# A change to a kernel

A Trainium2 kernel in Tile. Each change is traced through the code before it is run; then its result is given, and at the end why.

## The inputs

From the reference program:

~~~python
D_MODEL = 1024
BATCH = 1
SEQ = 2048
DEPTH = 1
CHUNK = 64
LRU_WIDTH = 512
LRU_HEADS = 8
LRU_HEAD_DIM = LRU_WIDTH // LRU_HEADS
LRU_CONV_WIDTH = 4
LRU_C = 8.0
GMLP_WIDTH = 512
GMLP_GROUPS = 4
GMLP_GROUP_DIM = GMLP_WIDTH // GMLP_GROUPS
GMLP_BLOCK = 128
MIX_WIDTH = LRU_WIDTH + GMLP_WIDTH
IN_COLS = 2 * LRU_WIDTH + 2 * GMLP_WIDTH
D_FF = 3 * D_MODEL
FFN_CONV_WIDTH = 3
N_MOD = 6
EPS = 1e-6
kernel_name = "hybrid_rglru_gmlp_convffn_block"
_first_inputs = setup_inputs
_narrow_inputs = setup_inputs
~~~

The reference program's inputs, by name, type and shape:

~~~text
x: float32 [1, 2048, 1024]
c: float32 [1, 1024]
w_ada: float32 [1, 1024, 6144]
b_ada: float32 [1, 6144]
g_mix_pre: float32 [1, 1024]
g_mix_post: float32 [1, 1024]
w_in: float32 [1, 1024, 2048]
conv_w: float32 [1, 4, 512]
conv_b: float32 [1, 512]
w_rgate: float32 [1, 8, 64, 64]
b_rgate: float32 [1, 8, 64]
w_igate: float32 [1, 8, 64, 64]
b_igate: float32 [1, 8, 64]
lru_a: float32 [1, 512]
v_norm_g: float32 [1, 512]
v_norm_b: float32 [1, 512]
w_spatial: float32 [1, 4, 128, 128]
b_spatial: float32 [1, 4, 128]
g_lru_out: float32 [1, 512]
g_gmlp_out: float32 [1, 512]
w_out: float32 [1, 1024, 1024]
g_ffn_pre: float32 [1, 1024]
g_ffn_post: float32 [1, 1024]
w_up: float32 [1, 1024, 6144]
ffn_conv_w: float32 [1, 3, 6144]
ffn_conv_b: float32 [1, 6144]
w_down: float32 [1, 3072, 1024]
~~~

## The kernel

This version passes the check below. Lines that stand in the diff are not repeated here, as marked.

~~~python
from contextlib import ExitStack
import numpy as np
import concourse.bass as bass
# ... lines 4 to 9 stand in the diff
ALU = mybir.AluOpType
P = 128
D = 1024
SEQ = 2048
ND = D // P
TC = 512
NC = SEQ // TC
FT = 1024
NFC = SEQ // FT
NF = 24
GRP = 4
NG = NF // GRP
EPS = 1e-6
_COLS = [("c", 8), ("b_ada", 48), ("g_mix_pre", 8), ("g_mix_post", 8), ("conv_w", 16), ("conv_b", 4),
         ("b_rgate", 4), ("b_igate", 4), ("lru_a", 4), ("g_lru_out", 4), ("g_gmlp_out", 4),
         ("g_ffn_pre", 8), ("g_ffn_post", 8), ("ffn_conv_w", 144), ("ffn_conv_b", 48)]
_OFF = {}
_n = 0
for _k, _w in _COLS:
    _OFF[_k] = _n
    _n += _w
NCOL = _n
@with_exitstack
def block_kernel(ctx: ExitStack, tc: tile.TileContext, xt, cols, rows, wada, win_s, win_v, wgate, wsp, wout, wup, wdown, out):
    nc = tc.nc
    const = ctx.enter_context(tc.tile_pool(name="const", bufs=1))
    hp = ctx.enter_context(tc.tile_pool(name="hp", bufs=16))
    wp = ctx.enter_context(tc.tile_pool(name="wp", bufs=3))
# ... lines 38 to 44 stand in the diff
    def t4(name):
        return tp.tile([P, 2, 512], F32, tag="t4", name=name)
    def y4(name):
        return tp.tile([P, 2, 512], F32R, tag="t4", name=name)
    def h4(name):
        return hp.tile([P, 2, 512], F32R, tag="h", name=name)
    def psum(name):
# ... lines 52 to 57 stand in the diff
        o = _OFF[name] + j
        return prm[:, o:o + 1]
# ... lines 60 to 111 stand in the diff
        pe.matmul(out=out, lhsT=wh, rhs=ml, start=False, stop=False)
        pe.matmul(out=out, lhsT=wl, rhs=mh, start=False, stop=last)
    def mm3x2(outs, w, ms, first, last):
        (wh, wl) = w
        for o, (mh, ml) in zip(outs, ms):
            pe.matmul(out=o, lhsT=wh, rhs=mh, start=first, stop=False)
# ... lines 118 to 232 stand in the diff
            for k2 in range(2):
                k = 2 * kp + k2
                for t in range(4):
                    o = pv[t // 2][:, t % 2]
                    hs, ls = ks(hi, k)[:, t * P:(t + 1) * P], ks(lo, k)[:, t * P:(t + 1) * P]
# ... lines 238 to 247 stand in the diff
            for b in range(2):
                t = 2 * j + b
                vec.bn_stats(out=st[:, t], in_=v[:, b])
                vec.bn_aggr(out=ag[:, t], in_=st[:, t])
            V.append(v)
        vec.tensor_scalar(out=rv, in0=ag[:, :, 1], scalar1=EPS, scalar2=None, op0=ALU.add)
        pool.tensor_tensor(out=rv, in0=rv, in1=mhalf, op=ALU.pow)
        for j in range(2):
            v = V[j]
# ... lines 257 to 327 stand in the diff
                    vec.scalar_tensor_tensor(out=t, in0=t, scalar=col(gname, 2 * j + b), in1=r, op0=ALU.mult, op1=ALU.mult)
                mk = y4 if c == NC - 1 else h4
# ... lines 330 to 387 stand in the diff
    def f_tile(name):
        return tp.tile([P, FT], F32, tag="t4", name=name)
    def up_block(C, blk):
        wh, wl = weight(wup[blk], [P, 8, P], f"wup{C}_{blk}")
        pt = ps.tile([P, FT], F32, tag="ps", name=f"up{C}_{blk}")
        outs = [pt[:, 0:512], pt[:, 512:1024]]
        for k in range(8):
            mm3x2(outs, (wh[:, k], wl[:, k]), [(ks(hh[0], k), ks(hh[1], k)) for hh in h2[C]], k == 0, k == 7)
        a = f_tile(f"a{C}_{blk}")
        w = [col("ffn_conv_w", t * 48 + blk) for t in range(3)]
        act.activation(out=a, in_=pt, func=AF.Identity, scale=w[2], bias=col("ffn_conv_b", blk))
        for t, s in ((1, 1), (0, 2)):
            vec.scalar_tensor_tensor(out=a[:, s:], in0=pt[:, :FT - s], scalar=w[t], in1=a[:, s:], op0=ALU.mult, op1=ALU.add)
        if C == 0:
            vec.tensor_copy(out=ftails[:, blk], in_=pt[:, FT - 2:FT])
        else:
            for t, s in ((1, 1), (0, 2)):
                vec.scalar_tensor_tensor(out=a[:, :s], in0=ftails[:, blk, 2 - s:], scalar=w[t], in1=a[:, :s], op0=ALU.mult, op1=ALU.add)
        return a
# ... lines 407 to 434 stand in the diff
            sa = None
            for d in range(ND):
                s = tp.tile([P, 512], F32, tag="t4", name=f"fs{C}{t}_{d}")
                act.activation(out=s, in_=acc[C][d][:, sl], func=AF.Square)
                if sa is None:
# ... lines 440 to 446 stand in the diff
                o = acc[C][d][:, sl]
# ... lines 448 to 466 stand in the diff
    x = a["x"][0]
    r = {}
    r["xt"] = x.reshape(NFC, FT, ND, P).transpose(0, 3, 2, 1)
    def cc(v):
        return np.asarray(v).reshape(-1, P).T
    parts = {"c": a["c"][0]}
    for k, _ in _COLS[1:]:
        parts[k] = a[k][0].reshape(-1)
# ... lines 475 to 481 stand in the diff
    g = np.zeros((2, 4, 2, 64, 2, 64), np.float32)
    for q, k in enumerate(("w_rgate", "w_igate")):
        wg = a[k][0].reshape(4, 2, 64, 64)
        for s in range(2):
            g[q, :, s, :, s, :] = wg[:, s]
    r["wgate"] = g.reshape(8, P, P).transpose(1, 0, 2)
    r["wsp"] = a["w_spatial"][0].transpose(2, 0, 1).reshape(P, 512)
    r["wout"] = a["w_out"][0].reshape(8, P, 8, P).transpose(2, 1, 0, 3)
    r["wup"] = a["w_up"][0].reshape(8, P, 48, P).transpose(2, 1, 0, 3)
    r["wdown"] = a["w_down"][0].reshape(NG, GRP, P, 4, 2, P).transpose(0, 3, 2, 4, 1, 5)
    return {k: np.ascontiguousarray(v) for k, v in r.items()}
_ARGS = ["xt", "cols", "rows", "wada", "win_s", "win_v", "wgate", "wsp", "wout", "wup", "wdown"]
def kernel(**inputs):
    import concourse.bacc as _bacc
    import concourse.tile as _tile
    from concourse import mybir as _mybir
    from concourse.bass_utils import run_bass_kernel_spmd as _run
    nc = _bacc.Bacc("TRN2", target_bir_lowering=False, num_devices=1)
    lay = _layout(inputs)
    arrays, args = {}, []
    for name in _ARGS:
        a = lay[name]
        arrays[f"in_{name}_dram"] = a
        args.append(nc.dram_tensor(f"in_{name}_dram", a.shape, _mybir.dt.from_np(a.dtype), kind="ExternalInput").ap())
    for i, (shape, dtype) in enumerate(_OUTS):
        dt = _mybir.dt.from_np(np.dtype(dtype))
        args.append(nc.dram_tensor(f"out_{i}_dram", shape, dt, kind="ExternalOutput").ap())
    with _tile.TileContext(nc) as tc:
        block_kernel(tc, *args)
    r = _run(nc, [arrays], core_ids=[0])
    got = r.results[0]["out_0_dram"]
    return np.ascontiguousarray(got.transpose(0, 3, 2, 1)).reshape(1, SEQ, D)
~~~

## The check

Each version is built for the chip and then run in the instruction-level simulator with its race detector on. The run must end, and the outputs must be finite and agree with the reference within bounds. A version can fail by a data race, a semaphore race, a deadlock, NaN or inf, wrong values, a read of memory that it has not written, or a refusal by the build. The simulator fills memory that was never written with NaN and refuses most reads of bytes that still belong to an earlier tile. Tile gives a tile its slot at its first write; tiles of one tag take their slots in the order in which the code first writes them, while other ready work may be reordered; a deadlock over slots is found when the kernel is built.

## Change 1, to the kernel above

~~~diff
--- before.py
+++ after.py
@@ -4,6 +4,7 @@
 import concourse.tile as tile
 from concourse import mybir
 from concourse._compat import with_exitstack
+from concourse.masks import make_identity
 F32 = mybir.dt.float32
 F32R = mybir.dt.float32r
 AF = mybir.ActivationFunctionType
@@ -38,7 +39,7 @@
     tp = ctx.enter_context(tc.tile_pool(name="tp", bufs=21))
     lp = ctx.enter_context(tc.tile_pool(name="lp", bufs=2))
     rp = ctx.enter_context(tc.tile_pool(name="rp", bufs=2))
-    sp = ctx.enter_context(tc.tile_pool(name="sp", bufs=4))
+    sp = ctx.enter_context(tc.tile_pool(name="sp", bufs=2))
     ps = ctx.enter_context(tc.tile_pool(name="ps", bufs=4, space=bass.MemoryType.PSUM))
     dram = ctx.enter_context(tc.tile_pool(name="dram", bufs=1, space=bass.MemoryType.DRAM))
     vec, act, pool, pe, sync = nc.vector, nc.scalar, nc.gpsimd, nc.tensor, nc.sync
@@ -52,6 +53,21 @@
         return ps.tile([P, 2, 512], F32, tag="ps", name=name)
     def bc2(ap):
         return ap.unsqueeze(1).broadcast_to([P, 2, 512])
+    def ks(ts, k):
+        return ts[k // 2][:, k % 2]
+    bg = []
+    def tick():
+        for g in list(bg):
+            try:
+                next(g)
+            except StopIteration:
+                bg.remove(g)
+    def drain():
+        while bg:
+            tick()
+    def wait(n):
+        for _ in range(n):
+            yield
     prm = const.tile([P, NCOL], F32, name="prm")
     sync.dma_start(out=prm, in_=cols)
     def col(name, j=0):
@@ -60,52 +76,37 @@
     def colr(name, j, n):
         o = _OFF[name] + j
         return prm[:, o:o + n]
-    ones1 = const.tile([P, 1], F32, name="ones1")
-    vec.memset(ones1, 1.0)
-    onesD = const.tile([P, P], F32, name="onesD")
-    vec.memset(onesD, 1.0 / D)
+    onesf = const.tile([P, P], F32, name="onesf")
+    vec.memset(onesf, 1.0 / D)
+    onesD = const.tile([P, P], F32R, name="onesD")
+    vec.tensor_copy(out=onesD, in_=onesf)
+    ident = const.tile([P, P], F32, name="ident")
+    make_identity(nc, ident)
     epst = const.tile([P, 1], F32, name="epst")
     vec.memset(epst, EPS)
     mhalf = const.tile([P, 4], F32, name="mhalf")
     pool.memset(mhalf, -0.5)
     x2d = dram.tile([NFC, P, ND, FT], F32, name="x2d")
-    def ada_load(pair, kb):
-        ts = []
-        for h in range(2):
-            t = lp.tile([P, 4, 256], F32, tag="ld", name=f"wada_{pair}_{kb}_{h}")
-            sync.dma_start(out=t, in_=wada[pair, kb, :, h])
-            ts.append(t)
-        return ts
-    modc = const.tile([P, 48], F32, name="modc")
-    def ada(pair, kb, ts):
-        acc = tp.tile([P, 256], F32, tag="t4", name=f"ada_{pair}_{kb}")
-        for kt in range(8):
-            w = ts[kt // 4][:, kt % 4]
-            if kt == 0:
-                vec.tensor_scalar(out=acc, in0=w, scalar1=cact[:, 0:1], scalar2=None, op0=ALU.mult)
-            else:
-                vec.scalar_tensor_tensor(out=acc, in0=w, scalar=cact[:, kt:kt + 1], in1=acc, op0=ALU.mult, op1=ALU.add)
-        pt = psum(f"adaps_{pair}_{kb}")
-        for m in range(2):
-            pe.matmul(out=pt[:, 0, m:m + 1], lhsT=acc[:, m * P:(m + 1) * P], rhs=ones1, start=True, stop=True)
-        for m in range(2):
-            j = (2 * pair + m) * 8 + kb
-            vec.tensor_tensor(out=modc[:, j:j + 1], in0=pt[:, 0, m:m + 1], in1=col("b_ada", j), op=ALU.add)
-    def split(hi, lo, src, eng):
+    def split(hi, lo, src, eng, leng=None):
         if eng == "act":
             act.copy(out=hi, in_=src)
         elif eng == "pool":
             pool.tensor_scalar(out=hi, in0=src, scalar1=1.0, scalar2=0.0, op0=ALU.mult, op1=ALU.add)
         else:
             vec.tensor_copy(out=hi, in_=src)
-        vec.tensor_tensor(out=lo, in0=src, in1=hi.bitcast(F32), op=ALU.subtract)
-    def weight(src, shape, name, eng="act"):
+        (leng or vec).tensor_tensor(out=lo, in0=src, in1=hi.bitcast(F32), op=ALU.subtract)
+    def weight(src, shape, name, eng="act", leng=None, mk=None):
         raw = wp.tile(shape, F32, tag="wraw", bufs=2, name=f"{name}_r")
         sync.dma_start(out=raw, in_=src)
-        hi = wp.tile(shape, F32R, tag="whi", name=f"{name}_h")
-        lo = wp.tile(shape, F32R, tag="wlo", name=f"{name}_l")
-        split(hi, lo, raw, eng)
+        if mk is None:
+            hi = wp.tile(shape, F32R, tag="whi", name=f"{name}_h")
+            lo = wp.tile(shape, F32R, tag="wlo", name=f"{name}_l")
+        else:
+            hi, lo = mk(shape, f"{name}_h"), mk(shape, f"{name}_l")
+        split(hi, lo, raw, eng, leng)
         return hi, lo
+    def h_like(shape, name):
+        return hp.tile(shape, F32R, tag="h", name=name)
     def mm3(out, w, m, first, last):
         (wh, wl), (mh, ml) = w, m
         pe.matmul(out=out, lhsT=wh, rhs=mh, start=first, stop=False)
@@ -118,115 +119,203 @@
             pe.matmul(out=o, lhsT=wh, rhs=ml, start=False, stop=False)
         for o, (mh, ml) in zip(outs, ms):
             pe.matmul(out=o, lhsT=wl, rhs=mh, start=False, stop=last)
-    def rms_bcast(ssum, scale, name, tag="r2", bufs=2):
+    def rms_split(ssum, name, n=512):
+        shl = y4(f"{name}_hl")
+        split(shl[:, 0, :n], shl[:, 1, :n], ssum, "dve")
+        return shl
+    def rms_bcast(shl, scale, name, tag="r2", bufs=2, n=512):
         pt = psum(f"{name}_m")
-        pe.matmul(out=pt[:, 0], lhsT=onesD, rhs=ssum, start=True, stop=True)
+        for q in range(2):
+            pe.matmul(out=pt[:, 0, :n], lhsT=onesD, rhs=shl[:, q, :n], start=(q == 0), stop=(q == 1))
         r = rp.tile([P, 512], F32, tag=tag, name=f"{name}_r", bufs=bufs)
-        act.activation(out=r, in_=pt[:, 0], func=AF.Sqrt, scale=scale, bias=epst)
-        vec.reciprocal(out=r, in_=r)
+        act.activation(out=r[:, :n], in_=pt[:, 0, :n], func=AF.Sqrt, scale=scale, bias=epst)
+        vec.reciprocal(out=r[:, :n], in_=r[:, :n])
         return r
-    def sumsq(tiles, name):
-        acc = None
-        for i, t in enumerate(tiles):
-            s = t4(f"{name}_s{i}")
-            act.activation(out=s, in_=t() if callable(t) else t, func=AF.Square)
-            if acc is None:
-                acc = s
+    class SumSq:
+        def __init__(self, name, eng=None):
+            self.acc, self.name, self.n, self.eng = None, name, 0, eng or pool
+        def add(self, t):
+            s = t4(f"{self.name}_s{self.n}")
+            self.n += 1
+            act.activation(out=s, in_=t, func=AF.Square)
+            if self.acc is None:
+                self.acc = s
             else:
-                pool.tensor_tensor(out=acc, in0=acc, in1=s, op=ALU.add)
-        vec.tensor_tensor(out=acc[:, 0], in0=acc[:, 0], in1=acc[:, 1], op=ALU.add)
-        return acc[:, 0]
-    def load_x(src, c, j, name):
-        x = lp.tile([P, 2, 512], F32, tag="ld", name=f"{name}_{j}")
+                self.eng.tensor_tensor(out=self.acc, in0=self.acc, in1=s, op=ALU.add)
+        def done(self):
+            a = self.acc
+            vec.tensor_tensor(out=a[:, 0], in0=a[:, 0], in1=a[:, 1], op=ALU.add)
+            return rms_split(a[:, 0], self.name)
+    def load_x(src, c, j, name, mk=None):
+        x = mk(f"{name}_{j}") if mk else lp.tile([P, 2, 512], F32, tag="ld", name=f"{name}_{j}")
         sync.dma_start(out=x, in_=src[c // 2, :, 2 * j:2 * j + 2, (c % 2) * 512:(c % 2) * 512 + 512])
         return x
+    rx = {}
+    h = {}
     def x_rms(c):
-        return rms_bcast(sumsq([lambda j=j: load_x(xt, c, j, f"xq{c}") for j in range(4)], f"n{c}"), 1.0, f"n{c}", "rr", 4)
-    def build_h(src, c, r, hi, lo, s, sh, name):
+        q = SumSq(f"n{c}")
+        for j in range(4):
+            q.add(load_x(xt, c, j, f"xq{c}"))
+            yield
+        yield
+        rx[c] = rms_bcast(q.done(), 1.0, f"n{c}", "rr", 4)
+    def build_h(src, c, hl, s, sh, name):
+        hi, lo = hl
+        r = rx[c]
         for j in range(4):
             x = load_x(src, c, j, name)
             vec.tensor_tensor(out=x, in0=x, in1=bc2(r), op=ALU.mult)
             for b in range(2):
                 d = 2 * j + b
                 act.activation(out=x[:, b], in_=x[:, b], func=AF.Identity, scale=s[:, d:d + 1], bias=sh[:, d:d + 1])
+            hi.append(h4(f"{name}hi{j}"))
+            lo.append(h4(f"{name}lo{j}"))
             split(hi[j], lo[j], x, "pool")
-    def h_tiles(name):
-        return [[h4(f"{name}{q}{j}") for j in range(4)] for q in ("hi", "lo")]
-    rx = {0: x_rms(0)}
+            yield
     cact = const.tile([P, 8], F32, name="cact")
     act.activation(out=cact, in_=colr("c", 0, 8), func=AF.Silu)
-    for kb in range(8):
-        ada(0, kb, ada_load(0, kb))
+    modc = const.tile([P, 48], F32, name="modc")
+    modv = modc.rearrange("p (m k) -> p m k", k=8)
+    bav = colr("b_ada", 0, 48).rearrange("p (m k) -> p m k", k=8)
+    def ada_load(pair, kb, mk=None):
+        ts = []
+        for q in range(2):
+            nm = f"wada_{pair}_{kb}_{q}"
+            t = mk(nm) if mk else lp.tile([P, 2, 512], F32, tag="ld", name=nm)
+            sync.dma_start(out=t, in_=wada[pair, kb, :, q])
+            ts.append(t.rearrange("p a (b c) -> p (a b) c", c=256))
+        return ts
+    def ada_acc(pair, kb, ts):
+        acc = sp.tile([P, 256], F32, tag="ada", name=f"ada_{pair}_{kb}")
+        for kt in range(8):
+            w = ts[kt // 4][:, kt % 4]
+            if kt == 0:
+                vec.tensor_scalar(out=acc, in0=w, scalar1=cact[:, 0:1], scalar2=None, op0=ALU.mult)
+            else:
+                vec.scalar_tensor_tensor(out=acc, in0=w, scalar=cact[:, kt:kt + 1], in1=acc, op0=ALU.mult, op1=ALU.add)
+        return acc
+    def ada_col(pair, kb, acc):
+        pt = psum(f"adaps_{pair}_{kb}")
+        for m in range(2):
+            pe.transpose(out=pt[:, 0, m * P:(m + 1) * P], in_=acc[:, m * P:(m + 1) * P], identity=ident)
+        o = modv[:, 2 * pair:2 * pair + 2, kb]
+        vec.tensor_reduce(out=o, in_=pt[:, 0, 0:256].rearrange("p (m c) -> p m c", c=P), axis=mybir.AxisListType.X, op=ALU.add)
+        vec.tensor_tensor(out=o, in0=o, in1=bav[:, 2 * pair:2 * pair + 2, kb], op=ALU.add)
+    def ada_task(pair):
+        prev = None
+        for kb in range(8):
+            acc = ada_acc(pair, kb, ada_load(pair, kb))
+            yield
+            if prev is not None:
+                ada_col(pair, kb - 1, prev)
+            prev = acc
+        yield
+        ada_col(pair, 7, prev)
     sm = const.tile([P, 8], F32, name="sm")
-    vec.scalar_tensor_tensor(out=sm, in0=modc[:, 8:16], scalar=1.0, in1=colr("g_mix_pre", 0, 8), op0=ALU.add, op1=ALU.mult)
     shm = modc[:, 0:8]
-    h = {}
-    h[0] = h_tiles("h0")
-    build_h(xt, 0, rx[0], h[0][0], h[0][1], sm, shm, "x0")
-    la = colr("lru_a", 0, 4)
-    sp_t = [const.tile([P, 4], F32, name=f"spt{i}") for i in range(5)]
-    e1, e2, e3, e4, spl = sp_t
-    vec.scalar_tensor_tensor(out=e1, in0=la, scalar=-1.0, in1=la, op0=ALU.mult, op1=ALU.max)
-    act.activation(out=e2, in_=e1, func=AF.Exp, scale=-1.0)
-    vec.tensor_scalar(out=e3, in0=e2, scalar1=2.0, scalar2=None, op0=ALU.add)
-    vec.reciprocal(out=e3, in_=e3)
-    vec.tensor_tensor(out=e2, in0=e2, in1=e3, op=ALU.mult)
-    vec.tensor_tensor(out=e3, in0=e2, in1=e2, op=ALU.mult)
-    NT = 15
-    vec.tensor_scalar(out=e4, in0=e3, scalar1=1.0 / (2 * NT + 1), scalar2=1.0 / (2 * NT - 1), op0=ALU.mult, op1=ALU.add)
-    for n in range(NT - 2, -1, -1):
-        vec.tensor_tensor(out=e4, in0=e4, in1=e3, op=ALU.mult)
-        vec.tensor_scalar(out=e4, in0=e4, scalar1=1.0 / (2 * n + 1), scalar2=None, op0=ALU.add)
-    vec.tensor_tensor(out=e4, in0=e4, in1=e2, op=ALU.mult)
-    vec.tensor_scalar(out=e1, in0=la, scalar1=-1.0, scalar2=0.0, op0=ALU.mult, op1=ALU.max)
-    vec.scalar_tensor_tensor(out=spl, in0=e4, scalar=2.0, in1=e1, op0=ALU.mult, op1=ALU.add)
-    m8sp = const.tile([P, 4], F32, name="m8sp")
-    vec.tensor_scalar(out=m8sp, in0=spl, scalar1=-8.0, scalar2=None, op0=ALU.mult)
-    p4sp = const.tile([P, 4], F32, name="p4sp")
-    vec.tensor_scalar(out=p4sp, in0=spl, scalar1=4.0, scalar2=None, op0=ALU.mult)
-    graw = lp.tile([P, 8, P], F32, tag="ld", name="graw")
-    sync.dma_start(out=graw, in_=wgate)
-    ghi = tp.tile([P, 8, P], F32R, tag="t4", name="ghi")
-    glo = tp.tile([P, 8, P], F32R, tag="t4", name="glo")
-    split(ghi, glo, graw, "pool")
-    vgb = tp.tile([P, 2, 512], F32, tag="t4", name="vgb")
-    sync.dma_start(out=vgb, in_=rows[0:2].partition_broadcast(P))
-    bw = tp.tile([P, 2, 512], F32, tag="t4", name="bw")
-    sync.dma_start(out=bw[:, 0], in_=rows[2].partition_broadcast(P))
-    sync.dma_start(out=bw[:, 1], in_=wsp)
-    vec.memset(bw[64:P, 1].rearrange("p (g i) -> p g i", i=P)[:, :, 0:64], 0.0)
-    vg, vb, bsp = vgb[:, 0], vgb[:, 1], bw[:, 0]
-    wsT = bw[:, 1].rearrange("p (g i) -> p g i", i=P)
+    gm = const.tile([P, 8], F32, name="gm")
+    sf = const.tile([P, 8], F32, name="sf")
+    shf = modc[:, 24:32]
+    gf = const.tile([P, 8], F32, name="gf")
     tails = const.tile([P, NC, 4, 3], F32, name="tails")
     hlast = const.tile([P, NC, 4], F32, name="hlast")
+    m8sp = const.tile([P, 4], F32, name="m8sp")
+    p4sp = const.tile([P, 4], F32, name="p4sp")
+    def softplus():
+        la = colr("lru_a", 0, 4)
+        e1, e2, e3, e4, spl = [const.tile([P, 4], F32, name=f"spt{i}") for i in range(5)]
+        vec.scalar_tensor_tensor(out=e1, in0=la, scalar=-1.0, in1=la, op0=ALU.mult, op1=ALU.max)
+        act.activation(out=e2, in_=e1, func=AF.Exp, scale=-1.0)
+        vec.tensor_scalar(out=e3, in0=e2, scalar1=2.0, scalar2=None, op0=ALU.add)
+        vec.reciprocal(out=e3, in_=e3)
+        vec.tensor_tensor(out=e2, in0=e2, in1=e3, op=ALU.mult)
+        vec.tensor_tensor(out=e3, in0=e2, in1=e2, op=ALU.mult)
+        nt = 9
+        vec.tensor_scalar(out=e4, in0=e3, scalar1=1.0 / (2 * nt + 1), scalar2=1.0 / (2 * nt - 1), op0=ALU.mult, op1=ALU.add)
+        for n in range(nt - 2, -1, -1):
+            vec.tensor_tensor(out=e4, in0=e4, in1=e3, op=ALU.mult)
+            vec.tensor_scalar(out=e4, in0=e4, scalar1=1.0 / (2 * n + 1), scalar2=None, op0=ALU.add)
+        vec.tensor_tensor(out=e4, in0=e4, in1=e2, op=ALU.mult)
+        vec.tensor_scalar(out=e1, in0=la, scalar1=-1.0, scalar2=0.0, op0=ALU.mult, op1=ALU.max)
+        vec.scalar_tensor_tensor(out=spl, in0=e4, scalar=2.0, in1=e1, op0=ALU.mult, op1=ALU.add)
+        vec.tensor_scalar(out=m8sp, in0=spl, scalar1=-8.0, scalar2=None, op0=ALU.mult)
+        vec.tensor_scalar(out=p4sp, in0=spl, scalar1=4.0, scalar2=None, op0=ALU.mult)
+    cm = {}
+    def mixer_consts():
+        graw = lp.tile([P, 8, P], F32, tag="ld", name="graw")
+        sync.dma_start(out=graw, in_=wgate)
+        ghi = tp.tile([P, 8, P], F32R, tag="t4", name="ghi")
+        glo = tp.tile([P, 8, P], F32R, tag="t4", name="glo")
+        split(ghi, glo, graw, "pool")
+        vgb = t4("vgb")
+        sync.dma_start(out=vgb, in_=rows[0:2].partition_broadcast(P))
+        bw = t4("bw")
+        sync.dma_start(out=bw[:, 0], in_=rows[2].partition_broadcast(P))
+        sync.dma_start(out=bw[:, 1], in_=wsp)
+        wsT = bw[:, 1].rearrange("p (g i) -> p g i", i=P)
+        vec.memset(wsT[64:P, :, 0:64], 0.0)
+        cm.update(ghi=ghi, glo=glo, vg=vgb[:, 0], vb=vgb[:, 1], bsp=bw[:, 0], wsT=wsT)
     Y, HU = {}, {}
-    def ks(ts, k):
-        return ts[k // 2][:, k % 2]
-    def mixer_z(c):
+    def zmm(c, out, w, k):
         hi, lo = h[c]
-        def zblock(b, out):
-            wh, wl = weight(win_s[b], [P, 8, P], f"win{c}_{b}")
-            for k in range(8):
-                mm3(out, (wh[:, k], wl[:, k]), (ks(hi, k), ks(lo, k)), k == 0, k == 7)
-        A = []
+        mm3(out, (w[0][:, k], w[1][:, k]), (ks(hi, k), ks(lo, k)), k == 0, k == 7)
+    def zblock(c, b, out):
+        w = weight(win_s[b], [P, 8, P], f"win{c}_{b}")
+        for k in range(8):
+            zmm(c, out, w, k)
+    def lru_conv(c, blk, pb, ab):
+        w = [col("conv_w", t * 4 + blk) for t in range(4)]
+        act.activation(out=ab, in_=pb, func=AF.Identity, scale=w[3], bias=col("conv_b", blk))
+        for t, s in ((2, 1), (1, 2), (0, 3)):
+            vec.scalar_tensor_tensor(out=ab[:, s:], in0=pb[:, :512 - s], scalar=w[t], in1=ab[:, s:], op0=ALU.mult, op1=ALU.add)
+        if c < NC - 1:
+            vec.tensor_copy(out=tails[:, c, blk], in_=pb[:, 509:512])
+        if c > 0:
+            tl = tails[:, c - 1, blk]
+            for t, s in ((2, 1), (1, 2), (0, 3)):
+                vec.scalar_tensor_tensor(out=ab[:, :s], in0=tl[:, 3 - s:], scalar=w[t], in1=ab[:, :s], op0=ALU.mult, op1=ALU.add)
+    def lru_gates(c, j, a):
+        xh, xl = y4(f"xch{c}_{j}"), y4(f"xcl{c}_{j}")
+        split(xh, xl, a, "pool")
+        yield
+        rr, ii = t4(f"r{c}_{j}"), t4(f"i{c}_{j}")
+        for g, dst, bn in ((0, rr, "b_rgate"), (1, ii, "b_igate")):
+            pt = psum(f"g{c}_{j}_{g}")
+            for b in range(2):
+                blk = 2 * j + b
+                mm3(pt[:, b], (cm["ghi"][:, g * 4 + blk], cm["glo"][:, g * 4 + blk]), (xh[:, b], xl[:, b]), True, True)
+            for b in range(2):
+                act.activation(out=dst[:, b], in_=pt[:, b], func=AF.Sigmoid, bias=col(bn, 2 * j + b))
+        vec.tensor_tensor(out=a, in0=a, in1=ii, op=ALU.mult)
+        HU.setdefault(c, ([], []))[0].append((rr, ii, a))
+    def lru_scan(c):
+        H = HU[c][0]
         for j in range(2):
-            pt = psum(f"lx{c}_{j}")
-            a = t4(f"xc{c}_{j}")
+            rr, e, a = H[j]
             for b in range(2):
                 blk = 2 * j + b
-                zblock(blk, pt[:, b])
-                pb, ab = pt[:, b], a[:, b]
-                w = [col("conv_w", t * 4 + blk) for t in range(4)]
-                act.activation(out=ab, in_=pb, func=AF.Identity, scale=w[3], bias=col("conv_b", blk))
-                for t, s in ((2, 1), (1, 2), (0, 3)):
-                    vec.scalar_tensor_tensor(out=ab[:, s:], in0=pb[:, :512 - s], scalar=w[t], in1=ab[:, s:], op0=ALU.mult, op1=ALU.add)
+                act.activation(out=e[:, b], in_=rr[:, b], func=AF.Exp, scale=m8sp[:, blk:blk + 1])
+                act.activation(out=rr[:, b], in_=rr[:, b], func=AF.Tanh, scale=p4sp[:, blk:blk + 1])
+            vec.scalar_tensor_tensor(out=rr, in0=e, scalar=1.0, in1=rr, op0=ALU.add, op1=ALU.mult)
+            vec.tensor_scalar(out=e, in0=rr, scalar1=-1.0, scalar2=1.0, op0=ALU.mult, op1=ALU.add)
+            vec.scalar_tensor_tensor(out=rr, in0=e, scalar=1.0, in1=rr, op0=ALU.add, op1=ALU.mult)
+        for j in range(2):
+            rr, e, a = H[j]
+            act.activation(out=rr, in_=rr, func=AF.Sqrt)
+            vec.tensor_tensor(out=a, in0=a, in1=rr, op=ALU.mult)
+            for b in range(2):
+                blk = 2 * j + b
+                init = 0.0 if c == 0 else hlast[:, c - 1, blk:blk + 1]
+                vec.tensor_tensor_scan(out=rr[:, b], data0=e[:, b], data1=a[:, b], initial=init, op0=ALU.mult, op1=ALU.add)
                 if c < NC - 1:
-                    vec.tensor_copy(out=tails[:, c, blk], in_=pb[:, 509:512])
-                if c > 0:
-                    tl = tails[:, c - 1, blk]
-                    for t, s in ((2, 1), (1, 2), (0, 3)):
-                        vec.scalar_tensor_tensor(out=ab[:, :s], in0=tl[:, 3 - s:], scalar=w[t], in1=ab[:, :s], op0=ALU.mult, op1=ALU.add)
-            A.append(a)
+                    vec.tensor_copy(out=hlast[:, c, blk:blk + 1], in_=rr[:, b, 511:512])
+            H[j] = rr
+    def lru_gate_out(c, j, pt):
+        g = t4(f"gg{c}_{j}")
+        act.activation(out=g, in_=pt, func=AF.Gelu_apprx_tanh)
+        return g
+    def v_proj(c):
+        hi, lo = h[c]
         pv = [psum(f"v{c}_{j}") for j in range(2)]
         for kp in range(4):
             wh, wl = weight(win_v[kp], [P, 2, 512], f"winv{c}_{kp}")
@@ -238,10 +327,12 @@
                     pe.matmul(out=o, lhsT=hs, rhs=wh[:, k2], start=(k == 0), stop=False)
                     pe.matmul(out=o, lhsT=hs, rhs=wl[:, k2], start=False, stop=False)
                     pe.matmul(out=o, lhsT=ls, rhs=wh[:, k2], start=False, stop=(k == 7))
+            if kp < 3:
+                tick()
         V = []
-        st = sp.tile([P, 4, 6], F32, tag="bst", name=f"bst{c}", bufs=2)
-        ag = sp.tile([P, 4, 2], F32, tag="bag", name=f"bag{c}", bufs=2)
-        rv = sp.tile([P, 4], F32, tag="rv", name=f"rv{c}", bufs=2)
+        st = sp.tile([P, 4, 6], F32, tag="bst", name=f"bst{c}")
+        ag = sp.tile([P, 4, 2], F32, tag="bag", name=f"bag{c}")
+        rv = sp.tile([P, 4], F32, tag="rv", name=f"rv{c}")
         for j in range(2):
             v = t4(f"vv{c}_{j}")
             act.activation(out=v, in_=pv[j], func=AF.Gelu_apprx_tanh)
@@ -257,71 +348,77 @@
             for b in range(2):
                 t = 2 * j + b
                 vec.tensor_scalar(out=v[:, b], in0=v[:, b], scalar1=ag[:, t, 0:1], scalar2=rv[:, t:t + 1], op0=ALU.subtract, op1=ALU.mult)
-            vec.tensor_tensor(out=v, in0=v, in1=bc2(vg), op=ALU.mult)
-            vec.tensor_tensor(out=v, in0=v, in1=bc2(vb), op=ALU.add)
-        H = []
+            vec.tensor_tensor(out=v, in0=v, in1=bc2(cm["vg"]), op=ALU.mult)
+            vec.tensor_tensor(out=v, in0=v, in1=bc2(cm["vb"]), op=ALU.add)
+        tick()
+        return V
+    def spatial(c, V, U):
         for j in range(2):
-            a = A[j]
-            xh, xl = y4(f"xch{c}_{j}"), y4(f"xcl{c}_{j}")
-            split(xh, xl, a, "pool")
-            rr, ii = t4(f"r{c}_{j}"), t4(f"i{c}_{j}")
-            for g, dst, bn in ((0, rr, "b_rgate"), (1, ii, "b_igate")):
-                pt = psum(f"g{c}_{j}_{g}")
+            pt = psum(f"s{c}_{j}").rearrange("p g (n i) -> p g n i", i=P)
+            for b in range(2):
+                g = 2 * j + b
+                for n in range(4):
+                    pe.matmul(out=pt[:, b, n], lhsT=V[n // 2][:, n % 2, g * P:(g + 1) * P], rhs=cm["wsT"][:, g], start=True, stop=True)
+            s = t4(f"sv{c}_{j}")
+            for b in range(2):
+                g = 2 * j + b
+                vec.tensor_tensor(out=s[:, b].rearrange("p (n i) -> p n i", i=P), in0=pt[:, b],
+                                  in1=cm["bsp"][:, g * P:(g + 1) * P].unsqueeze(1).broadcast_to([P, 4, P]), op=ALU.add)
+            vec.tensor_tensor(out=U[j], in0=U[j], in1=s, op=ALU.mult)
+    def mixer_z(c, first=None):
+        gates = []
+        if first is None:
+            A = []
+            for j in range(2):
+                pt = psum(f"lx{c}_{j}")
+                a = t4(f"xc{c}_{j}")
                 for b in range(2):
-                    blk = 2 * j + b
-                    mm3(pt[:, b], (ghi[:, g * 4 + blk], glo[:, g * 4 + blk]), (xh[:, b], xl[:, b]), True, True)
-                for b in range(2):
-                    act.activation(out=dst[:, b], in_=pt[:, b], func=AF.Sigmoid, bias=col(bn, 2 * j + b))
-            vec.tensor_tensor(out=a, in0=a, in1=ii, op=ALU.mult)
-            e = ii
-            for b in range(2):
-                blk = 2 * j + b
-                act.activation(out=e[:, b], in_=rr[:, b], func=AF.Exp, scale=m8sp[:, blk:blk + 1])
-                act.activation(out=rr[:, b], in_=rr[:, b], func=AF.Tanh, scale=p4sp[:, blk:blk + 1])
-            vec.scalar_tensor_tensor(out=rr, in0=e, scalar=1.0, in1=rr, op0=ALU.add, op1=ALU.mult)
-            vec.tensor_scalar(out=e, in0=rr, scalar1=-1.0, scalar2=1.0, op0=ALU.mult, op1=ALU.add)
-            vec.scalar_tensor_tensor(out=rr, in0=e, scalar=1.0, in1=rr, op0=ALU.add, op1=ALU.mult)
-            act.activation(out=rr, in_=rr, func=AF.Sqrt)
-            vec.tensor_tensor(out=a, in0=a, in1=rr, op=ALU.mult)
-            for b in range(2):
-                blk = 2 * j + b
-                init = 0.0 if c == 0 else hlast[:, c - 1, blk:blk + 1]
-                vec.tensor_tensor_scan(out=rr[:, b], data0=e[:, b], data1=a[:, b], initial=init, op0=ALU.mult, op1=ALU.add)
-                if c < NC - 1:
-                    vec.tensor_copy(out=hlast[:, c, blk:blk + 1], in_=rr[:, b, 511:512])
-            H.append(rr)
+                    zblock(c, 2 * j + b, pt[:, b])
+                    lru_conv(c, 2 * j + b, pt[:, b], a[:, b])
+                    tick()
+                A.append(a)
+                gates.append(lru_gates(c, j, a))
+                next(gates[j])
+            G = []
+        else:
+            A, G = first
+            for j in range(2):
+                gates.append(lru_gates(c, j, A[j]))
+                next(gates[j])
+        V = v_proj(c)
+        for g in gates:
+            for _ in g:
+                pass
+        lru_scan(c)
+        for j in range(len(G), 2):
+            pt = psum(f"lg{c}_{j}")
+            for b in range(2):
+                zblock(c, 4 + 2 * j + b, pt[:, b])
+                tick()
+            G.append(lru_gate_out(c, j, pt))
+        U = HU[c][1]
         for j in range(2):
-            pt = psum(f"lg{c}_{j}")
-            for b in range(2):
-                zblock(4 + 2 * j + b, pt[:, b])
-            g = t4(f"gg{c}_{j}")
-            act.activation(out=g, in_=pt, func=AF.Gelu_apprx_tanh)
-            vec.tensor_tensor(out=H[j], in0=H[j], in1=g, op=ALU.mult)
-        U = []
+            vec.tensor_tensor(out=HU[c][0][j], in0=HU[c][0][j], in1=G[j], op=ALU.mult)
         for j in range(2):
             pt = psum(f"u{c}_{j}")
             for b in range(2):
-                zblock(8 + 2 * j + b, pt[:, b])
+                zblock(c, 8 + 2 * j + b, pt[:, b])
+                tick()
             u = t4(f"uu{c}_{j}")
             act.activation(out=u, in_=pt, func=AF.Gelu_apprx_tanh)
             U.append(u)
-        for j in range(2):
-            pt = psum(f"s{c}_{j}").rearrange("p g (n i) -> p g n i", i=P)
-            for b in range(2):
-                g = 2 * j + b
-                for n in range(4):
-                    pe.matmul(out=pt[:, b, n], lhsT=V[n // 2][:, n % 2, g * P:(g + 1) * P], rhs=wsT[:, g], start=True, stop=True)
-            s = t4(f"sv{c}_{j}")
-            for b in range(2):
-                g = 2 * j + b
-                vec.tensor_tensor(out=s[:, b].rearrange("p (n i) -> p n i", i=P), in0=pt[:, b],
-                                  in1=bsp[:, g * P:(g + 1) * P].unsqueeze(1).broadcast_to([P, 4, P]), op=ALU.add)
-            vec.tensor_tensor(out=U[j], in0=U[j], in1=s, op=ALU.mult)
-        HU[c] = H, U
+        spatial(c, V, U)
     def mixer_norm(c):
         Y[c] = []
-        for tiles, gname, name in ((HU[c][0], "g_lru_out", f"rl{c}"), (HU[c][1], "g_gmlp_out", f"rg{c}")):
-            r = rms_bcast(sumsq(tiles, name), 2.0, name)
+        rs = []
+        for tiles, name in zip(HU[c], (f"rl{c}", f"rg{c}")):
+            q = SumSq(name)
+            for t in tiles:
+                q.add(t)
+            yield
+            rs.append(rms_bcast(q.done(), 2.0, name))
+        yield
+        for tiles, gname, name, r in zip(HU[c], ("g_lru_out", "g_gmlp_out"), (f"rl{c}", f"rg{c}"), rs):
             for j in range(2):
                 for b in range(2):
                     t = tiles[j][:, b]
@@ -330,58 +427,110 @@
                 yt = mk(f"{name}h{j}"), mk(f"{name}l{j}")
                 split(yt[0], yt[1], tiles[j], "pool")
                 Y[c].append(yt)
-    def post(O, x, gcol, r, j):
-        for b in range(2):
-            o = O[j][:, b]
-            vec.scalar_tensor_tensor(out=o, in0=o, scalar=gcol[:, 2 * j + b:2 * j + b + 1], in1=r, op0=ALU.mult, op1=ALU.mult)
-        vec.tensor_tensor(out=O[j], in0=O[j], in1=x, op=ALU.add)
+            yield
     def mixer_out(c):
         Yt = Y[c]
         O = []
+        q = SumSq(f"rp{c}")
         for j in range(4):
             pt = psum(f"o{c}_{j}")
             for b in range(2):
                 wh, wl = weight(wout[2 * j + b], [P, 8, P], f"wout{c}_{j}_{b}")
                 for k in range(8):
                     mm3(pt[:, b], (wh[:, k], wl[:, k]), (Yt[k // 2][0][:, k % 2], Yt[k // 2][1][:, k % 2]), k == 0, k == 7)
+                tick()
             o = t4(f"oo{c}_{j}")
             act.copy(out=o, in_=pt)
+            q.add(o)
             O.append(o)
-        r = rms_bcast(sumsq(O, f"rp{c}"), 1.0, f"rp{c}")
+        return O, q
+    def mixer_post(c, O, q):
+        yield
+        r = rms_bcast(q.done(), 1.0, f"rp{c}")
+        q = SumSq(f"rq{c}")
         for j in range(4):
-            post(O, load_x(xt, c, j, f"xr{c}"), gm, r, j)
+            x = load_x(xt, c, j, f"xr{c}")
+            for b in range(2):
+                o = O[j][:, b]
+                vec.scalar_tensor_tensor(out=o, in0=o, scalar=gm[:, 2 * j + b:2 * j + b + 1], in1=r, op0=ALU.mult, op1=ALU.mult)
+            vec.tensor_tensor(out=O[j], in0=O[j], in1=x, op=ALU.add)
             sync.dma_start(out=x2d[c // 2, :, 2 * j:2 * j + 2, (c % 2) * 512:(c % 2) * 512 + 512], in_=O[j])
-        rx[c] = rms_bcast(sumsq(O, f"rq{c}"), 1.0, f"rq{c}", "rr", 4)
-    def make_h(c):
-        h[c] = h_tiles(f"h{c}")
-        rx[c] = x_rms(c)
-        build_h(xt, c, rx[c], h[c][0], h[c][1], sm, shm, f"x{c}")
-    make_h(1)
-    mixer_z(0)
-    for pair in (1, 2):
-        for kb in range(8):
-            ada(pair, kb, ada_load(pair, kb))
-    gm = const.tile([P, 8], F32, name="gm")
+            q.add(O[j])
+            yield
+        yield
+        rx[c] = rms_bcast(q.done(), 1.0, f"rq{c}", "rr", 4)
+    def h_task(c, rms=True):
+        if rms:
+            yield from x_rms(c)
+            yield
+        h[c] = ([], [])
+        yield from build_h(xt, c, h[c], sm, shm, f"x{c}")
+    q0 = SumSq("n0", vec)
+    x0 = [load_x(xt, 0, j, "x0", t4) for j in range(4)]
+    for x in x0:
+        q0.add(x)
+    ada0 = [ada_load(0, 0, t4)]
+    fw = []
+    def first_weight(b):
+        fw.append(weight(win_s[b], [P, 8, P], f"win0_{b}", "act", pool, h_like if b < 4 else None))
+    for b in range(3):
+        first_weight(b)
+    ada0.append(ada_load(0, 1, t4))
+    for b in range(3, 6):
+        first_weight(b)
+    rx[0] = rms_bcast(q0.done(), 1.0, "n0", "rr", 4)
+    fp = [psum(f"first{j}") for j in range(3)]
+    h[0] = ([], [])
+    hi, lo = h[0]
+    for kb in range(8):
+        if kb + 2 < 8:
+            ada0.append(ada_load(0, kb + 2, t4))
+        ada_col(0, kb, ada_acc(0, kb, ada0[kb]))
+        vec.scalar_tensor_tensor(out=sm[:, kb:kb + 1], in0=modc[:, 8 + kb:9 + kb], scalar=1.0, in1=col("g_mix_pre", kb), op0=ALU.add, op1=ALU.mult)
+        if kb % 2 == 0:
+            hi.append(h4(f"x0hi{kb}"))
+            lo.append(h4(f"x0lo{kb}"))
+        x = ks(x0, kb)
+        vec.tensor_tensor(out=x, in0=x, in1=rx[0], op=ALU.mult)
+        act.activation(out=x, in_=x, func=AF.Identity, scale=sm[:, kb:kb + 1], bias=shm[:, kb:kb + 1])
+        split(ks(hi, kb), ks(lo, kb), x, "act")
+        for b in range(6):
+            zmm(0, fp[b // 2][:, b % 2], fw[b], kb)
+    softplus()
+    mixer_consts()
+    A0 = []
+    for j in range(2):
+        a = t4(f"xc0_{j}")
+        for b in range(2):
+            lru_conv(0, 2 * j + b, fp[j][:, b], a[:, b])
+        A0.append(a)
+    G0 = [lru_gate_out(0, 0, fp[2])]
+    bg.append(h_task(1))
+    mixer_z(0, (A0, G0))
+    drain()
+    bg += [mixer_norm(0), ada_task(1), x_rms(2)]
+    mixer_z(1)
+    drain()
     vec.tensor_tensor(out=gm, in0=modc[:, 16:24], in1=colr("g_mix_post", 0, 8), op=ALU.mult)
-    sf = const.tile([P, 8], F32, name="sf")
+    bg += [h_task(2, False)]
+    O, q = mixer_out(0)
+    drain()
+    bg += [mixer_post(0, O, q), mixer_norm(1), ada_task(2), x_rms(3)]
+    mixer_z(2)
+    drain()
     vec.scalar_tensor_tensor(out=sf, in0=modc[:, 32:40], scalar=1.0, in1=colr("g_ffn_pre", 0, 8), op0=ALU.add, op1=ALU.mult)
-    shf = modc[:, 24:32]
-    gf = const.tile([P, 8], F32, name="gf")
     vec.tensor_tensor(out=gf, in0=modc[:, 40:48], in1=colr("g_ffn_post", 0, 8), op=ALU.mult)
-    mixer_norm(0)
-    for c in range(1, NC):
-        mixer_z(c)
-        if c + 1 < NC:
-            make_h(c + 1)
-            mixer_out(c - 1)
-            mixer_norm(c)
+    bg += [h_task(3, False)]
+    O, q = mixer_out(1)
+    drain()
+    bg += [mixer_post(1, O, q), mixer_norm(2)]
+    mixer_z(3)
+    drain()
     h2 = {}
-    def make_h2(C):
-        h2[C] = []
-        for t in range(2):
-            hh = h_tiles(f"f{C}{t}")
-            build_h(x2d, 2 * C + t, rx[2 * C + t], hh[0], hh[1], sf, shf, f"xf{C}{t}")
-            h2[C].append(hh)
+    def h2_task(C, t):
+        hh = ([], [])
+        h2.setdefault(C, []).append(hh)
+        yield from build_h(x2d, 2 * C + t, hh, sf, shf, f"xf{C}{t}")
     ftails = const.tile([P, 2 * NF, 2], F32, name="ftails")
     acc = {}
     YF = {}
@@ -407,28 +556,48 @@
     def up_pair(C, f):
         g = up_block(C, f)
         act.activation(out=g, in_=g, func=AF.Gelu_apprx_tanh)
+        tick()
         v = up_block(C, NF + f)
         vec.tensor_tensor(out=g, in0=g, in1=v, op=ALU.mult)
         yh = tp.tile([P, FT], F32R, tag="t4", name=f"fyh{C}_{f}")
         yl = tp.tile([P, FT], F32R, tag="t4", name=f"fyl{C}_{f}")
         split(yh, yl, g, "pool")
         YF[C, f] = (yh, yl)
+        tick()
+    def down_w(C, g, dp, mk=None):
+        return weight(wdown[g, dp], [P, 2, GRP, P], f"wd{C}_{g}_{dp}", mk=mk)
+    def down_add(C, g, d, pt, sl=slice(0, FT)):
+        if g == 0:
+            act.copy(out=acc[C][d], in_=pt)
+        else:
+            vec.tensor_tensor(out=acc[C][d][:, sl], in0=pt, in1=acc[C][d][:, sl], op=ALU.add)
+    def halves(C, f):
+        yh, yl = YF[C, f]
+        return [(yh[:, 512 * t:512 * t + 512], yl[:, 512 * t:512 * t + 512]) for t in range(2)]
     def down(C, g):
         if g == 0:
             acc[C] = [f_tile(f"acc{C}_{d}") for d in range(ND)]
         for dp in range(4):
-            wh, wl = weight(wdown[g, dp], [P, 2, GRP, P], f"wd{C}_{g}_{dp}")
-            for b in range(2):
-                d = 2 * dp + b
-                pt = ps.tile([P, FT], F32, tag="ps", name=f"dn{C}_{g}_{d}")
+            wh, wl = down_w(C, g, dp)
+            for b in range(2):
+                pt = ps.tile([P, FT], F32, tag="ps", name=f"dn{C}_{g}_{2 * dp + b}")
                 for i in range(GRP):
-                    yh, yl = YF[C, GRP * g + i]
-                    ms = [(yh[:, 512 * t:512 * t + 512], yl[:, 512 * t:512 * t + 512]) for t in range(2)]
-                    mm3x2([pt[:, 0:512], pt[:, 512:1024]], (wh[:, b, i], wl[:, b, i]), ms, i == 0, i == GRP - 1)
-                if g == 0:
-                    act.copy(out=acc[C][d], in_=pt)
-                else:
-                    vec.tensor_tensor(out=acc[C][d], in0=pt, in1=acc[C][d], op=ALU.add)
+                    mm3x2([pt[:, 0:512], pt[:, 512:1024]], (wh[:, b, i], wl[:, b, i]), halves(C, GRP * g + i), i == 0, i == GRP - 1)
+                down_add(C, g, 2 * dp + b, pt)
+                tick()
+    def down_last(C):
+        g = NG - 1
+        for dq in range(2):
+            w = [down_w(C, g, 2 * dq + e) for e in range(2)]
+            pts = [ps.tile([P, FT], F32, tag="ps", name=f"dn{C}_{g}_{4 * dq + e}") for e in range(4)]
+            for part in (range(GRP - 1), range(GRP - 1, GRP)):
+                for e in range(4):
+                    wh, wl = w[e // 2]
+                    for i in part:
+                        mm3x2([pts[e][:, 0:512], pts[e][:, 512:1024]], (wh[:, e % 2, i], wl[:, e % 2, i]), halves(C, GRP * g + i), i == 0, i == GRP - 1)
+                    if i == GRP - 1:
+                        down_add(C, g, 4 * dq + e, pts[e])
+                    tick()
     def final(C):
         for t in range(2):
             sl = slice(512 * t, 512 * t + 512)
@@ -440,7 +609,11 @@
                     sa = s
                 else:
                     pool.tensor_tensor(out=sa, in0=sa, in1=s, op=ALU.add)
-            r = rms_bcast(sa, 1.0, f"fr{C}{t}")
+                if d % 4 == 3:
+                    yield
+            yield
+            r = rms_bcast(rms_split(sa, f"fr{C}{t}"), 1.0, f"fr{C}{t}")
+            yield
             for d in range(ND):
                 xr = lp.tile([P, 512], F32, tag="ld", name=f"fx{C}{t}_{d}")
                 sync.dma_start(out=xr, in_=x2d[C, :, d, sl])
@@ -448,19 +621,69 @@
                 vec.scalar_tensor_tensor(out=o, in0=o, scalar=gf[:, d:d + 1], in1=r, op0=ALU.mult, op1=ALU.mult)
                 vec.tensor_tensor(out=o, in0=o, in1=xr, op=ALU.add)
                 sync.dma_start(out=out[C, :, d, sl], in_=o)
-    mixer_out(NC - 2)
-    mixer_norm(NC - 1)
-    make_h2(0)
-    mixer_out(NC - 1)
+                if d % 2:
+                    yield
+    def finish(C):
+        g = NG - 1
+        w = [down_w(C, g, dp, h_like) for dp in range(4)]
+        pieces = [(0, 512), (512, 256), (768, 256)]
+        def chain(n, s0, ln, sa, T):
+            yield
+            r = rms_bcast(rms_split(sa, f"fr{C}{n}", ln), 1.0, f"fr{C}{n}", n=ln)
+            yield
+            per = 1024 // ln
+            for e, t in enumerate(T):
+                xr = hp.tile([P, per, ln], F32, tag="h", name=f"fx{C}{n}_{e}")
+                sync.dma_start(out=xr, in_=x2d[C, :, per * e:per * (e + 1), s0:s0 + ln])
+                vec.tensor_tensor(out=t, in0=t, in1=r[:, :ln].unsqueeze(1).broadcast_to([P, per, ln]), op=ALU.mult)
+                vec.tensor_tensor(out=t, in0=t, in1=xr, op=ALU.add)
+                sync.dma_start(out=out[C, :, per * e:per * (e + 1), s0:s0 + ln], in_=t)
+                yield
+        for n, (s0, ln) in enumerate(pieces):
+            sl = slice(s0, s0 + ln)
+            per = 1024 // ln
+            T = []
+            sa = None
+            for d in range(ND):
+                wh, wl = w[d // 2]
+                pt = ps.tile([P, ln], F32, tag="ps", name=f"dn{C}_{g}_{d}_{n}")
+                for i in range(GRP):
+                    yh, yl = YF[C, GRP * g + i]
+                    mm3(pt, (wh[:, d % 2, i], wl[:, d % 2, i]), (yh[:, sl], yl[:, sl]), i == 0, i == GRP - 1)
+                down_add(C, g, d, pt, sl)
+                s = tp.tile([P, ln], F32, tag="t4", name=f"fs{C}{n}_{d}")
+                a = acc[C][d][:, sl]
+                act.activation(out=s, in_=a, func=AF.Square)
+                if d % per == 0:
+                    T.append(hp.tile([P, per, ln], F32, tag="h", name=f"ft{C}{n}_{d}"))
+                act.activation(out=T[-1][:, d % per], in_=a, func=AF.Copy, scale=gf[:, d:d + 1])
+                if sa is None:
+                    sa = s
+                else:
+                    vec.tensor_tensor(out=sa, in0=sa, in1=s, op=ALU.add)
+                tick()
+            bg.append(chain(n, s0, ln, sa, T))
+        drain()
+    bg += [mixer_norm(3), h2_task(0, 0)]
+    O, q = mixer_out(2)
+    drain()
+    bg += [mixer_post(2, O, q), h2_task(0, 1)]
+    O, q = mixer_out(3)
+    drain()
+    bg.append(mixer_post(3, O, q))
     for C in range(NFC):
         for f in range(NF):
             up_pair(C, f)
             if f % GRP == 0 and f:
                 down(C, f // GRP - 1)
+        drain()
         if C + 1 < NFC:
-            make_h2(C + 1)
-        down(C, NG - 1)
-        final(C)
+            bg += [h2_task(C + 1, 0), h2_task(C + 1, 1)]
+            down_last(C)
+            drain()
+            bg.append(final(C))
+        else:
+            finish(C)
 _OUTS = [((NFC, P, ND, FT), "float32")]
 def _layout(i):
     a = {k: np.asarray(v) for k, v in i.items()}
@@ -475,7 +698,7 @@
     r["cols"] = np.concatenate([cc(parts[k]) for k, _ in _COLS], axis=1)
     r["rows"] = np.stack([a["v_norm_g"][0], a["v_norm_b"][0], a["b_spatial"][0].reshape(-1)], axis=0)
     w = a["w_ada"][0].reshape(8, P, 3, 2, 8, P).transpose(2, 4, 1, 0, 3, 5)
-    r["wada"] = w.reshape(3, 8, P, 2, 4, 256)
+    r["wada"] = w.reshape(3, 8, P, 2, 2, 512)
     w = a["w_in"][0]
     r["win_s"] = w[:, :1536].reshape(8, P, 12, P).transpose(2, 1, 0, 3)
     r["win_v"] = w[:, 1536:].reshape(4, 2, P, 512).transpose(0, 2, 1, 3)
~~~

### Trace

1. The diff, in order.
- `make_identity` import; `sp` goes from 4 bufs to 2.
- `ks`, the task list `bg`, `tick`, `drain`, `wait`.
- `onesD` becomes F32R, copied from `onesf`; `ident` is new.
- `split`/`weight` gain `leng` and `mk`; `h_like` puts weights in tag "h".
- `rms_split` takes a new "t4" tile; `SumSq` replaces `sumsq`.
- `x_rms`, `build_h`, `mixer_norm`, `mixer_post`, `final` become generators.
- `ada_*` uses a transpose plus `tensor_reduce`, accumulator tag "ada".
- `softplus` is shortened to `nt = 9`; `mixer_consts` and `mixer_z` are split into pieces.
- A new start sequence uses `fp[0..2]` in PSUM.
- `down_last` and `finish` are added; `final(0)` now runs as a background task under C = 1.
- `wada` is reshaped to `(3, 8, P, 2, 2, 512)`.

2. SBUF space, in bytes per partition. tp 21·4096 = 86016; hp 16·4096 = 65536; wp (2+3+3)·4096 = 32768; lp 8192; rp 2·2048 + 4·2048 = 12288. These make 204800. sp: 2048 + 192 + 64 + 64 = 2368. const, padded to 32: prm 1280, three 512s, modc 192, tails 192, ftails 384, hlast 64, the small tiles 448, in all 4096. The total is 211264 against about 212,800 (about 208 KiB). It fits, with about 1,500 left.

3. PSUM: four slots of 4096 bytes are all 8 banks. At the start `fp` holds three and `adaps_0_kb` takes the fourth. Each `fp[j][:, b]` is 512 fp32, a bank of its own, so the six interleaved groups with `start` at k == 0 do not clear each other's bits. The PSUM page of the Trainium skill makes the bank × quadrant the zero region, which is respected.

4. `ada_col`: does it yield the same column? The transpose gives partition c, free p; the reduce over X sums over p; `modv[:, 2*pair:2*pair+2, kb]` is column `(2*pair+m)*8+kb`, as before. The `wada` reshape keeps byte order, and `p (a b) c` with c=256 restores kt. Both operands and the identity are F32. The result agrees.

5. `softplus` with nt = 9: z² ≤ 1/9, so the first dropped term is near (1/9)^10/21, below fp32. `onesD` = 2^-10 is exact in F32R, and the hi and lo parts of the sum are both multiplied. Values hold.

6. Tag "h", 16 slots. Start: four weights × 2 = 8, plus h0's 8 = 16. mixer_z(0): h0 8 + h1 8. mixer_z(1): h1 8 + Y0 8. mixer_out(0): Y0 8 + h2 8. The pattern repeats through c = 3; Y3 goes to "t4" by `mk = y4 if c == NC - 1`. Never above 16.

7. Tag "r2", 2 slots. Question: in mixer_z(2), `mixer_post(0)` holds its r over ticks 2 to 5 while `mixer_norm(1)` takes rl at tick 2 and rg at tick 3, three at once. The remaining reads of post's r are `scalar_tensor_tensor(out=o, in0=o, ..., in1=r)` on O tiles already written; they need nothing from rg, so as ready work they can go ahead of the blocked write and free the slot. No cycle here.

8. Tag "t4", 21 slots, mixer phase. Fullest point tried: mixer_z(2), with consts 4, HU1 4, O up to 4, accumulators 3, xc 1 to 2, xh/xl 2. With O falling one per tick this reaches about 19. mixer_out(3): Y3 8, O2 4, O3 4, accumulators 2, about 18 and a transient. Both stay within 21.

9. Tag "t4" in the FFN, C = 0. Before `down(0, g)` the set is acc 8, four YF pairs 8, then g, yh, yl: 19. `mixer_post(3)` needs 7 ticks and f = 0..3 alone give 8, so it is finished before acc[0] is written. Fits.

10. Tag "t4" in C = 1, where `bg.append(final(C))` runs task final(0) alongside. `final` reads `acc[C][d][:, sl]` for t = 0 and t = 1, so all eight acc[0] tiles live until the output loop of t = 1. Its ticks: 1 and 2 squares (`if d % 4 == 3`); 3 bare yield; 4 `rms_split`; 5 to 8 outputs (`if d % 2`); then t = 1: 9 and 10 squares; 11 bare yield; 12 `rms_bcast(rms_split(sa, ...))`; 13 to 16 outputs.

11. Each `up_pair` ticks twice, so f = 0..4 uses ticks 1 to 10. Tick 10 sees acc[0] 8, YF[1,0..4] 10, sa 1, a transient s: 20, which fits. Then `if f % GRP == 0 and f` calls `down(1, 0)`. Its d = 0 does `act.copy(out=acc[C][d], in_=pt)`, the first write of acc[1][0], then tick 11. d = 1 first-writes acc[1][1], then tick 12.

12. Live at tick 12: acc[0] 8, YF 10, acc[1] 2, sa 1 = 21, every slot. Now `shl = y4(f"{name}_hl")` is first written by `split(shl[:, 0, :n], ..., ssum, "dve")`, which reads sa. It needs a 22nd slot.

13. Question: can any of the 21 be released without that write, as in step 7?
- sa: its last readers are the two instructions of this very split.
- acc[0]: the last accesses are t = 1's outputs, which need r, computed from shl.
- acc[1][0..1]: live to the end of C = 1.
- YF[1,4]: read by `down(1, 1)`, later still.
- YF[1,0..3]: read by the matmuls of all d = 0..7. The d = 2 result is copied into acc[1][2], a "t4" first write that the code places after shl, so it cannot overtake. The PSUM tile fr01_m is likewise first written between dn d = 1 and d = 2 and needs shl, so dn d = 2 cannot get its PSUM slot ahead of it. Even with that order ignored, four PSUM slots cannot hold six uncopied results.
So shl waits on slots whose releases all wait on shl.

14. The count depends on f_tile, y4 and YF all using tag "t4" (`tp.tile([P, FT], F32R, tag="t4", ...)`) and on `tp` having `bufs=21`; all are printed. The mixer's consts are dead by then, and the 21 holds no transient.

15. Remaining places. `finish(1)` puts weights 8, T 4 per piece and xr in "h" after h2[1] is dead; three pieces overlap by a chain each, and x2d reads follow drained writes. The new names `cm`, `rx`, `h` are filled before their reads by the `drain()` calls. No race shows.

16. Weighing: one fault, the slot cycle on tag "t4" at tick 12 of final(0) inside `down(1, 0)`. It follows from the code's own order of first writes and does not depend on a timing, and the build is expected to meet it before any value is computed. Forecast: deadlock found at build.

Verdict before the run: it deadlocks (chance of passing: 6 in 100).

### Result

The version deadlocked.

~~~text
DeadlockException: Deadlock detected!
Tile fx01_2_10411 (needed by I-10412, InstDMACopy from kernel.py::619) is waiting for a slot of tag 'ld' of pool 'lp' (bufs=2); all of that tag's slots are held by fx01_0_10375, fx01_1_10380.
Tile fr01_hl_10334 (needed by I-10335, InstTensorCopy from kernel.py::96) is waiting for a slot of tag 't4' of pool 'tp' (bufs=21); all of that tag's slots are held by acc0_0_5667, acc0_1_5668, acc0_2_5669, acc0_3_5670, acc0_4_5671, acc0_5_5672, acc0_6_5673, acc0_7_5674, acc1_0_10268, acc1_1_10269, fs01_0_10179, fyh1_0_9668, fyh1_1_9808, fyh1_2_9955, fyh1_3_10103, fyh1_4_10252, fyl1_0_9669, fyl1_1_9809, fyl1_2_9956, fyl1_3_10104, fyl1_4_10253.
Tile wup1_5_h_10559 (needed by I-10561, InstTensorCopy from kernel.py::92) is waiting for a slot of tag 'whi' of pool 'wp' (bufs=3); all of that tag's slots are held by wd1_0_1_h_10345, wd1_0_2_h_10423, wd1_0_3_h_10501.
Tile wup1_6_r_10685 (needed by I-10686, InstDMACopy from kernel.py::100) is waiting for a slot of tag 'wraw' of pool 'wp' (bufs=2); all of that tag's slots are held by wup1_29_r_10619, wup1_5_r_10557.
If the tiles on a line above must be live at the same time, raise bufs= for their tag or give some of them another tag.
  line 732, in kernel: with _tile.TileContext(nc) as tc:
~~~

## Trying a fix

Steps 12 and 13 found this fault. On the message's t4 line, fr01_hl_10334 is the 22nd tile; the 21 holders are acc0_0 to acc0_7, acc1_0, acc1_1, fs01_0 and ten fyh1/fyl1 tiles. final(0) must release acc[0] before down(1, 0) writes acc[1].

~~~diff
--- before.py
+++ after.py
@@ -675,4 +675,6 @@
         for f in range(NF):
             up_pair(C, f)
+            if f == GRP:
+                drain()
             if f % GRP == 0 and f:
                 down(C, f // GRP - 1)
~~~

The drain places ticks 11 to 16 of final(0) ahead of acc1_0. At fr01_hl the t4 count is 8 acc0, 10 YF and sa, so shl is the 20th of 21; the outputs then free acc[0]. For C = 0 mixer_post(3) has already ended, so nothing moves. finish(1) reaches about 20 in t4 and 15 in h. No space is added. The remaining risk is a race or wrong values that the build failure hid. Chance of passing: 85 in 100.

The patched version passed the check.

The pass confirms that moving the last ticks of `final(0)` ahead of `down(1, 0)` cures the slot cycle; the patched version was not run on a chip. It gives up their interleaving with `down(1, 0)`; the background task stays. "final(0) must release acc[0] before down(1, 0) writes acc[1]" is too strong: it suffices that the split tile is first written before acc1_1. No second place shows this fault.

## Why change 1 failed

Tiles of one tag are first written in code order, and a background task places its first writes among the foreground's. A tile deadlocks when every holder of its tag's slots waits on it, directly or through a chain of other waits; a later first write of this tag, or of another such as the PSUM tag, can be a link of that chain. The order of first writes is as the check states it.

The first kernel had the same two-pass `final`, but called it whole before the next C began and with no split tile.

On a chip. The build stops while the instructions are being ordered, so no program exists and nothing reaches a chip.

The trace in hindsight. Steps 10 to 13 decided it, and the run bears out the count of step 12. Two slips: step 15 says "T 4 per piece". With `per = 1024 // ln`, the 512 piece has 4 tiles and each 256 piece has 2. Step 15 also credits the `drain()` calls with filling `cm`, `rx` and `h`; `cm` is filled by the direct call `mixer_consts()`, and `rx[0]` and `h[0]` by the start sequence. Neither slip carries weight in the verdict. The "about 19" of step 8 is an estimate, not a full count. The patched version keeps the "r2" pattern of step 7 and that mixer schedule, so both doubts close for the build.

To carry over. When a stage is turned into a background task, count the live tiles of each tag it shares, those of the task and of the foreground together, at every first write of that tag by either while the task is open. Then ask whether any holder can be released without that write.
